# A change to a kernel

A Trainium2 kernel in raw Bass. Each change is traced through the code before it is run; then its result is given, and at the end why.

## The inputs

From the reference program:

~~~python
D_MODEL = 1024
BATCH = 1
SEQ = 256
DEPTH = 1
D_MIX = D_MODEL
ATTN_HEAD_DIM = 64
ATTN_HEADS = (D_MIX // 2) // ATTN_HEAD_DIM
ATTN_KV_HEADS = 2
ATTN_WIDTH = ATTN_HEADS * ATTN_HEAD_DIM
ATTN_KV_WIDTH = ATTN_KV_HEADS * ATTN_HEAD_DIM
WINDOW = 128
BLOCK = 128
ROPE_THETA = 10000.0
GLA_HEADS = 4
GLA_WIDTH = D_MIX - ATTN_WIDTH
GLA_DV = GLA_WIDTH // GLA_HEADS
GLA_DK = GLA_DV // 2
GLA_QK_WIDTH = GLA_HEADS * GLA_DK
GLA_GATE_RANK = 16
GLA_GATE_TAU = 16.0
GLA_CHUNK = 64
D_FF = 2816
PLE_DIM = 256
EPS = 1e-6
IN_SIZES = (ATTN_WIDTH, ATTN_KV_WIDTH, ATTN_KV_WIDTH,
            GLA_QK_WIDTH, GLA_QK_WIDTH, GLA_WIDTH, GLA_GATE_RANK, GLA_WIDTH)
D_IN = sum(IN_SIZES)
DEPTH_2 = 2
N_AB_LAYERS = (DEPTH_2 + 1) // 2
N_C_LAYERS = DEPTH_2 // 2
M_HEADS = 4
M_QK_DIM = 64
M_V_DIM = 128
M_CHUNK = 64
GATE_SOFTCAP = 15.0
G_HEADS = 4
G_K_DIM = 128
G_V_DIM = 128
G_CHUNK = 64
SHORT_CONV = 4
C_HEADS = 8
C_K_DIM = D_MODEL // C_HEADS
C_V_DIM = D_MODEL // C_HEADS
C_CHUNK = 32
def setup_inputs(seed=0):
    out = dict(first_inputs(seed))
    for name, value in second_inputs(seed + 1).items():
        if name != "x":
            out[name + "_2"] = value
    return out
def setup_inputs(seed=0):
    import zlib
    import numpy as np
    out = dict(_drawn_inputs(seed))
    spreads = {}
    factors = {'q_norm': 6.104,
     'k_norm': 5.215,
     'attn_sinks': 31.34,
     'ple_gate_norm': 3.801,
     'ffn_conv_b_2': 2.739}
    for name, (base, spread) in spreads.items():
        noise = np.random.default_rng([zlib.crc32(name.encode()), seed]).standard_normal(out[name].shape)
        drawn = base * np.exp(spread * noise) if base else spread * noise
        out[name] = __import__('jax').numpy.asarray(drawn.astype(out[name].dtype))
    for name, factor in factors.items():
        out[name] = (out[name] * factor).astype(out[name].dtype)
    return out
~~~

## The kernel

This version passes the check below. Parts that the changes do not touch are left out, as marked.

~~~python
from contextlib import ExitStack
import numpy as np
import concourse.bass as bass
from concourse import mybir
F32 = mybir.dt.float32
F32R = mybir.dt.float32r
U32 = mybir.dt.uint32
ALU = mybir.AluOpType
ACT = mybir.ActivationFunctionType
AX_X = mybir.AxisListType.X
P = 128
SEQ = 256
NT = SEQ // P
D = 1024
KC = D // P
F = 2816
FC = F // P
GROUP = 256
GROUPS = F // GROUP
BANK = 512
# ... lines 21 to 25 left out
PARTS = [("ffn0", 3 * GROUPS), ("mix0", 10), ("mix0o", 4), ("ffn1", 3 * GROUPS), ("emb", 1), ("ple", 4),
         ("ab", 15), ("abo", 4), ("ffn2", 3 * GROUPS), ("hg", 16), ("hgo", 4), ("ffn3", 3 * GROUPS)]
# ... lines 28 to 30 left out
def shape_constants():
# ... lines 32 to 39 left out
    ang = (np.arange(SEQ, dtype=np.float32)[:, None] * freq[None, :]).reshape(NT, P, 32)
# ... lines 41 to 49 left out
class Steps:
    def __init__(self, nc, ctx, numbered):
        self.nc, self.ctx, self.numbered = nc, ctx, numbered
        self.sems, self.count, self.made = {}, {}, {}
# ... lines 54 to 57 left out
    def did(self, engine, name):
        assert name not in self.made, name
        self.count[engine] = self.count.get(engine, 0) + 1
        self.made[name] = (f"{engine}_done", self.count[engine])
# ... lines 62 to 67 left out
def build(nc, A, out, numbered, stop=None):
    const_at, _ = shape_constants()
    ctx = ExitStack()
    with ctx:
        steps = Steps(nc, ctx, numbered)
        after = steps.after
        def sb(name, shape, dt=F32):
            return ctx.enter_context(nc.sbuf_tensor(name, shape, dt))
        def sem(name):
            return ctx.enter_context(nc.semaphore(name))
# ... lines 78 to 80 left out
        xh = sb("xh", [P, KC, SEQ], F32R)
        xl = sb("xl", [P, KC, SEQ], F32R)
        hidh = sb("hidh", [P, 2, 2, SEQ], F32R)
        hidl = sb("hidl", [P, 2, 2, SEQ], F32R)
# ... lines 85 to 90 left out
        psum = ctx.enter_context(nc.psum_tensor("psum", [P, 8, BANK], F32))
# ... lines 92 to 100 left out
        def bank(b, a=0, n=BANK):
            return psum[:, b, a:a + n]
# ... lines 103 to 107 left out
        cg = arena[:, 2048:4096].rearrange("p (a g c t) -> p a g c t", a=2, g=2, c=2)
# ... lines 109 to 111 left out
        taps = sb("taps", [P, 2, 4, 2 * FC])
# ... lines 113 to 120 left out
        conv_mid = sem("conv_mid")
        conv_one = sem("conv_one")
        conv_all = sem("conv_all")
# ... lines 124 to 183 left out
        def sp_ffn(sp, n):
# ... lines 185 to 191 left out
            s += 3 * (GROUPS - 3)
            for m in (0, 1):
                sp_gate_up(sp, s + 2 * m, 0, n, GROUPS - 2 + m)
            for m in range(3):
                sp_down(sp, s + 4 + m, 0, n, GROUPS - 3 + m)
        def ffn_loop(eng, body):
            body(0)
            with eng.Fori(1, GROUPS // 2 - 1) as i:
# ... lines 200 to 218 left out
        def three(pe_out, sh, sl, mh, ml, start, stop):
            nc.tensor.matmul(pe_out, sh, mh, start=start, stop=False, skip_group_check=True)
            nc.tensor.matmul(pe_out, sh, ml, start=False, stop=False, skip_group_check=True)
            return nc.tensor.matmul(pe_out, sl, mh, start=False, stop=stop, skip_group_check=True)
# ... lines 223 to 239 left out
        def act_rstds(act, name, r, total, count):
            nc.scalar.activation(r, total, ACT.Ln, scale=1.0 / count, bias=eps_col).then_inc(*steps.did("act", f"{name}.log"))
            act.wait_ge(*after(f"{name}.log"))
            nc.scalar.activation(r, r, ACT.Exp, scale=-0.5).then_inc(*steps.did("act", name))
        def pool_rstd(pool, name, total, n, count, scratch):
            nc.gpsimd.tensor_scalar(scratch, total, 1.0 / count, EPS, ALU.mult, ALU.add)\
# ... lines 246 to 269 left out
        def act_squares(act, src, total, t, b, done):
            nc.scalar.activation(cut(nrm, t, b), src, ACT.Square, scale=float(D) ** -0.5, accum_out=total[:, 2 * t + b:2 * t + b + 1])\
                .then_inc(*steps.did("act", done))
# ... lines 273 to 497 left out
                    pe_idle_products(pe, 6, 4)
                piece(0, 1)
                pe.wait_ge(*after(f"{X}.xl01"))
                piece(0, 2)
            first, second = IDLE_BANK.get(X, (4, 4))
            pe_idle_products(pe, IDLE_TURN.get(X, 0), first)
            pe_turn_second(pe, X)
            pe_idle_products(pe, IDLE_TURNED.get(X, 0), second)
            if piece:
                piece(0, 3)
                for k in range(4):
                    if k % 2 == 0:
                        wait_turned(pe, X, k // 2)
                    piece(1, k)
        def wait_turned(pe, X, b):
            pe.wait_ge(*after(f"{X}.xl1{b}"))
        def pe_piece(pe, p, hi, lo, start, i=0, tile=None):
            pe.wait_ge(lo_done, p + 1 + 2 * RING * i)
            wh, wl = weights(p, 1, D)
            for t, b in BANKS:
                if tile in (None, t):
                    tok, col = slice(t * P, t * P + P), slice(b * BANK, b * BANK + BANK)
                    last = three(bank(2 * t + b), hi[:, tok], lo[:, tok], wh[:, 0, col], wl[:, 0, col], start=start, stop=False)
            if tile != 0:
                last.then_inc(used, 1)
        def pe_last_pieces(pe, X, p, parts, split=(), ready={}):
            following = dict(steps_of).get(X)
            early = EARLY_TURN.get(X) if following else None
            rest = [n for n in range(len(parts)) if n not in split]
            order = [(0, b, n) for b in range(2) for n in split]
            order += [(0, b, n) for b in range(2) for n in rest]
            order += [(1, b, n) for b in range(2) for n in range(len(parts))]
            waited = set()
            for t, b, n in order:
                if n not in waited:
                    waited.add(n)
                    if n in ready:
                        pe.wait_ge(*ready[n])
                    pe.wait_ge(lo_done, p + n + 1)
                if (t, b, n) == (1, 1, early):
                    pe_turn_first(pe, following)
                hi, lo = parts[n]
                tok, col = slice(t * P, t * P + P), slice(b * BANK, b * BANK + BANK)
                wh, wl = weights(p + n, 1, D)
                last = three(bank(2 * t + b), hi[:, tok], lo[:, tok], wh[:, 0, col], wl[:, 0, col],
                             start=False, stop=(n == len(parts) - 1))
                if (t, b) == (1, 1):
                    last.then_inc(used, 1)
                elif n == len(parts) - 1:
                    last.then_inc(*steps.did("pe", f"{X}.acc{t}{b}"))
        def pe_out(pe, part, k, tile=None):
            if k == 0 and tile is None:
                wait_turned(pe, part, 0)
            pe_piece(pe, 2 * first_slot[part] + k, xh[:, k, :], xl[:, k, :], k == 0, tile=tile)
        def pe_out_last(pe, part):
            wait_turned(pe, part, 1)
            first = 4
            for k in range(4, first):
                pe_out(pe, part, k)
            pe_last_pieces(pe, part, 2 * first_slot[part] + first, [(xh[:, k, :], xl[:, k, :]) for k in range(first, 8)])
        def pe_unit(pe, p, rows=(), columns=(), shape=(4, 512), which=(0, 1, 2, 3), tile=None):
            for k in which:
                pe.wait_ge(lo_done, p + k + 1)
                wh, wl = weights(p + k, shape[0] // 2, shape[1])
                for kk in range(2):
                    kc = 2 * k + kk
                    for c0, c1, outs, starts in rows:
                        for t in range(NT) if tile is None else (tile,):
                            tok = slice(t * P, t * P + P)
                            last = three(outs[t], xh[:, kc, tok], xl[:, kc, tok], wh[:, kk, c0:c1], wl[:, kk, c0:c1],
                                         start=(kc == 0 and starts[t]), stop=(kc == KC - 1))
                    for c0, o, starts in columns:
                        c1 = c0 + o.shape[0]
                        last = three(o, wh[:, kk, c0:c1], wl[:, kk, c0:c1], xh[:, kc, :], xl[:, kc, :],
                                     start=(kc == 0 and starts), stop=(kc == KC - 1))
                if tile != 0:
                    last.then_inc(used, 1)
        def out_splits(split, eng, part, which):
            for k in which:
                split(eng, 2 * first_slot[part] + k, (2, D))
# ... lines 578 to 583 stand in the diff
            for k in range(4):
                if isinstance(g, int) and g == 0 and k % 2 == 0:
                    wait_turned(pe, f"ffn{n}", k // 2)
                pe.wait_ge(lo_done, p + k + 1 + 2 * RING * i)
                wh, wl = weights(p + k, 2, 512)
                for kk in range(2):
                    kc = 2 * k + kk
# ... lines 591 to 599 stand in the diff
            for c in range(2):
                pe_piece(pe, p + c, hidh[:, q, c, :], hidl[:, q, c, :], False, i)
        def pe_ffn(pe, n):
            X = f"ffn{n}"
            p = 2 * first_slot[X]
            pe_between(pe, X)
            pe_gate_up(pe, n, 0, 0, p, 0)
            for b in range(4):
                nc.tensor.matmul(bank(b), zero_r[:, :], xh[:, 0:2, :], start=True, stop=True, skip_group_check=True)
            def body(i):
                for half in range(2):
                    q = p + 4 + 6 * half
                    pe_gate_up(pe, n, i * 2 + half + 1, (half + 1) % 2, q, i)
                    pe_down(pe, n, i * 2 + half, half, q + 4, i)
            ffn_loop(pe, body)
            b = tail_at(p)
            for m in range(2):
                pe_gate_up(pe, n, GROUPS - 2 + m, 1 - m, b + 4 * m, 0)
            pe_down(pe, n, GROUPS - 3, 0, b + 8, 0)
            pe.wait_ge(hid_lo, n * GROUPS + GROUPS - 1)
            if n == 1:
                pe_turn_p(pe)
            pe_last_pieces(pe, X, b + 10, [(hidh[:, q, c, :], hidl[:, q, c, :]) for q in (1, 0) for c in range(2)],
                           split=(0, 1), ready={2: (hid_lo, n * GROUPS + GROUPS)})
        def tail_at(p):
            return p + 4 + 6 * (GROUPS - 3)
        def act_hidden(act, n, g, q, p, i):
            G0 = n * GROUPS
            first = isinstance(g, int) and g == 0
            act.wait_ge(used, p + 2 * RING * i - (0 if first else 2))
            if n < 2:
                nc.scalar.activation(sg[:, q], psum[:, 4 + 2 * q:6 + 2 * q, 0:256], ACT.Silu).then_inc(sg_ready, 1)
                return
# ... lines 633 to 642 stand in the diff
        def dve_hidden(dve, n, g, q, i):
            G0 = n * GROUPS
            if n < 2:
                dve.wait_ge(sg_ready, g + G0 + 1)
# ... lines 647 to 665 stand in the diff
            if not (isinstance(g, int) and g < 2):
                act.wait_ge(used, p - 6 + 2 * RING * i)
            nc.scalar.activation(hidh[:, q], hp[:, q], ACT.Copy).then_inc(hid_hi, 1)
        def dve_hid_lo(dve, n, g, q):
            dve.wait_ge(hid_hi, g + n * GROUPS + 1)
            nc.vector.tensor_tensor(hidl[:, q], hp[:, q], hidh[:, q].bitcast(F32), ALU.subtract).then_inc(hid_lo, 1)
        def act_ffn(act, n, following):
            p = 2 * first_slot[f"ffn{n}"]
            def body(i):
                for half in range(2):
                    q, g = p + 4 + 6 * half, i * 2 + half
                    early = 4 if isinstance(g, int) and g == 0 else 2
                    for k in range(early):
                        split_hi(act, q + k, i=i)
                    act_hidden(act, n, g, half, q, i)
                    for k in range(early, 4):
                        split_hi(act, q + k, i=i)
                    act_hid_hi(act, n, g, half, q, i)
                    for k in range(4, 6):
                        split_hi(act, q + k, shape=(2, D), i=i)
            ffn_loop(act, body)
            b, g = tail_at(p), GROUPS - 1
            tail_splits = lambda *which: [split_hi(act, b + k) for k in which]
            tail_splits(0, 1)
            act_hidden(act, n, g - 2, 0, b, 0)
            tail_splits(2, 3)
            act_hid_hi(act, n, g - 2, 0, b, 0)
            tail_splits(4, 5, 6, 7)
            act_hidden(act, n, g - 1, 1, b + 6, 0)
            act_hid_hi(act, n, g - 1, 1, b + 6, 0)
            tail_splits(8, 9, 10, 11, 12)
            act_hidden(act, n, g, 0, b + 10, 0)
            tail_splits(13)
            act_hid_hi(act, n, g, 0, b + 16, 0)
            first_pieces(split_hi, act, following, (0, 1))
            if n == 1:
                act_turn_p(act)
        def dve_ffn(dve, n, following):
            p = 2 * first_slot[f"ffn{n}"]
            def body(i):
                for half in range(2):
                    q, g = p + 4 + 6 * half, i * 2 + half
                    early = 4 if isinstance(g, int) and g == 0 else 2
                    for k in range(early):
                        split_lo(dve, q + k, i=i)
                    dve_hidden(dve, n, g, half, i)
                    for k in range(early, 4):
                        split_lo(dve, q + k, i=i)
                    dve_hid_lo(dve, n, g, half)
                    for k in range(4, 6):
                        split_lo(dve, q + k, shape=(2, D), i=i)
            ffn_loop(dve, body)
            b, g = tail_at(p), GROUPS - 1
            tail_splits = lambda *which: [split_lo(dve, b + k) for k in which]
            tail_splits(0, 1)
            dve_hidden(dve, n, g - 2, 0, 0)
            tail_splits(2, 3)
            dve_hid_lo(dve, n, g - 2, 0)
            tail_splits(4, 5, 6, 7)
            dve_hidden(dve, n, g - 1, 1, 0)
            dve_hid_lo(dve, n, g - 1, 1)
            tail_splits(8, 9, 10, 11, 12)
            dve_hidden(dve, n, g, 0, 0)
            tail_splits(13)
            dve_hid_lo(dve, n, g, 0)
            first_pieces(split_lo, dve, following, (0, 1))
            if n == 1:
                dve_turn_p(dve)
        def rows(a):
            return a.rearrange("p (b n) -> p b n", b=2)
        def more_pieces(split, eng, st):
            if st in ("ple", "ab"):
                first_pieces(split, eng, st, (4, 5))
        def first_pieces(split, eng, st, which):
            for k in which if st in stages else ():
                if st in ("ple", "ab"):
                    first, shape = (2 * first_slot["emb"], (2, D)) if st == "ple" else (2 * first_slot["ab"], (8, 16))
                    split(eng, first + k, shape if k < 2 else (4, 512) if st == "ab" else (2, D))
                else:
                    split(eng, 2 * first_slot[st] + k)
# ... lines 746 to 793 left out
        def pe_a_proj(pe):
# ... lines 795 to 801 left out
            pe_unit(pe, piece_at(X, 2), columns=[(0, bank(5, 0, 256), True), (128, bank(5, 256, 256), False),
                                                 (256, psum[0:16, 6, 0:256], True)], shape=(4, 272))
        def act_a_rows(act):
            act.wait_ge(used, piece_at("mix0", 2))
            sq = sqa.rearrange("p (t n) -> p t n", t=NT)
            nc.scalar.activation(sq[:, :, 0:512], psum[:, 0:2, :], ACT.Square).then_inc(*steps.did("act", "a.sq"))
            nc.scalar.activation(sq[:, :, 512:640], psum[:, 2:4, 0:128], ACT.Square).then_inc(*steps.did("act", "a.sk"))
            nc.scalar.activation(av, psum[:, 2:4, 128:256], ACT.Copy).then_inc(*steps.did("act", "a.v"))
# ... lines 810 to 818 left out
        def dve_a_rows(dve):
# ... lines 820 to 822 left out
            nc.vector.tensor_tensor(kn.rearrange("p (t k d) -> p t k d", t=2, k=2),
                                    psum[:, 2:4, 0:128].rearrange("p t (k d) -> p t k d", k=2),
                                    r[:, :, 8:10].unsqueeze(3).broadcast_to([P, 2, 2, 64]), ALU.mult)\
                .then_inc(*steps.did("dve", "a.kn"))
            nc.vector.tensor_tensor(qn.rearrange("p (t k d) -> p t k d", t=2, k=8),
                                    psum[:, 0:2, :].rearrange("p t (k d) -> p t k d", k=8),
# ... lines 829 to 870 left out
        def act_a_turned(act):
            act.wait_ge(*after("a.T"))
            nc.scalar.activation(rows(qT), psum[:, 0:2, :], ACT.Copy).then_inc(*steps.did("act", "a.qT"))
# ... lines 874 to 984 left out
        def dve_g_k(dve):
            dve.wait_ge(used, piece_at("mix0", 3))
            nc.vector.tensor_copy(gk, bank(5)).then_inc(*steps.did("dve", "g.k"))
            nc.vector.tensor_copy(glrT, psum[0:16, 6, 0:256]).then_inc(*steps.did("dve", "g.rT"))
# ... lines 989 to 1088 left out
        def dve_g_put(dve, s):
# ... lines 1090 to 1092 left out
            if n == 0:
                nc.vector.tensor_copy(g_cross, psum[:, b:b + 2, 0:256]).then_inc(*steps.did("dve", "g.put0"))
# ... lines 1095 to 1097 left out
            at, new = g_at.rearrange("p q n -> p (q n)"), psum[:, b:b + 2, :].rearrange("p q n -> p (q n)")
# ... lines 1099 to 1152 left out
        def act_g_square(act):
            act.wait_ge(*after("g.O"))
            nc.scalar.activation(osq.rearrange("p (t n) -> p t n", t=NT), psum[:, 4:6, :], ACT.Square)\
                .then_inc(*steps.did("act", "g.osq"))
        def dve_g_out(dve):
# ... lines 1158 to 1161 left out
            nc.vector.tensor_tensor(sil, psum[:, 4:6, :], sil, ALU.mult).then_inc(*steps.did("dve", "g.og"))
# ... lines 1163 to 1283 left out
        def pe_ple(pe):
            pe.wait_ge(*after("emb.xl"))
            p = 2 * first_slot["emb"]
            for c in range(2):
                pe.wait_ge(lo_done, p + c + 1)
                wh, wl = weights(p + c, 1, D)
                for t, b in BANKS:
                    tok, col = slice(t * P, t * P + P), slice(b * BANK, b * BANK + BANK)
                    last = three(bank(4 + 2 * t + b), xh[:, 4 + c, tok], xl[:, 4 + c, tok], wh[:, 0, col], wl[:, 0, col],
# ... lines 1293 to 1296 left out
        def made(t):
            return psum[:, 4 + 2 * t:6 + 2 * t, :]
# ... lines 1299 to 1362 left out
        def dve_conv_rest(dve, name):
            b = conv_banks(name)
            for k in (2, 1, 0):
                dve.wait_ge(*after(f"{name}.c{k + 1}"))
                lag = 3 - k
                for c in range(4):
                    y = Y[name][:, c * 256 + lag:c * 256 + 256]
                    last = nc.vector.scalar_tensor_tensor(y, bank(b[c // 2], (c % 2) * 256, 256 - lag), conv_tap(name, k, c), y,
# ... lines 1371 to 1375 left out
        def pe_ab_first(pe):
            def piece(t, k):
                if k == (0 if t else 2):
                    if t == 1:
                        wait_turned(pe, "ab", 1)
                    for m in range(2):
                        pe.wait_ge(lo_done, ab_p["small"] + m + 1)
                        wh, wl = weights(ab_p["small"] + m, 4, 16)
                        for kk in range(4):
                            kc = 4 * m + kk
                            tok = slice(t * P, t * P + P)
                            last = three(bank(7, t * 16, 16), xh[:, kc, tok], xl[:, kc, tok], wh[:, kk, :], wl[:, kk, :],
                                         start=(kc == 0 and t == 0), stop=(kc == KC - 1))
# ... lines 1389 to 1429 left out
        def pe_gate_sums(pe):
# ... lines 1431 to 1446 left out
            pe.wait_ge(*after("gate.col"))
# ... lines 1448 to 1452 left out
        def dve_gate_rows(dve):
            dve.wait_ge(*after("gate.col"))
            dve.wait_ge(*after("gate.rowm"))
            c, x4 = by_t(gcum), mE.rearrange("p (k n) -> p k n", k=4)
            r4 = psum[:, 4:6, :].rearrange("p b (k n) -> p (b k) n", k=2)
# ... lines 1458 to 1461 left out
        def dve_delta_exponents(dve):
# ... lines 1463 to 1465 left out
            nc.vector.tensor_tensor(heads4(dE0), psum[:, 6:8, :].rearrange("p t (k d) -> p t k d", k=4),
# ... lines 1467 to 1489 left out
        def dve_m_v(dve):
            dve.wait_ge(used, ab_p["mv"] + 4)
            dve.wait_ge(*after("gate.ei"))
            nc.vector.tensor_tensor(heads4(mvE), psum[:, 0:2, :].rearrange("p t (k d) -> p t k d", k=4), spread_heads(gei), ALU.mult)\
# ... lines 1494 to 1527 left out
        def dve_m_out(dve):
# ... lines 1529 to 1536 left out
            nc.vector.tensor_tensor(m4, psum[:, 2:4, :].rearrange("p t (k d) -> p t k d", k=4), spread_heads(m_den), ALU.mult)\
# ... lines 1538 to 1556 left out
        def act_row_squares(act, name, sq):
            act.wait_ge(*after(f"{name}.R"))
            b = ROW_BANKS[name]
            nc.scalar.activation(by_t(sq), psum[:, b:b + 2, :], ACT.Square).then_inc(*steps.did("act", f"{name}.sq"))
# ... lines 1561 to 1563 left out
        def dve_row_scale(dve, name, dst, r, ready, done):
# ... lines 1565 to 1567 left out
            nc.vector.tensor_tensor(heads4(dst), psum[:, b:b + 2, :].rearrange("p t (k d) -> p t k d", k=4), spread_heads(r), ALU.mult)\
                .then_inc(*steps.did("dve", done))
        def pool_delta(pool):
            for name, ss, count, r in (("m", m_ss, P, m_r), ("dk", k_ss, 1, k_r), ("dq", q_ss, 1, q_r)):
                pool.wait_ge(*after(f"{name}.ss"))
                pool_rstd(pool, f"{name}.rr", ss, 8, count, r)
# ... lines 1574 to 1577 left out
            for name, a, at, done in (("m.sig", arena[:, 9216:10240], 0, "m.sigg"), ("d.gate", gtmp, 512, "ab.last")):
                pool.wait_ge(*after(name))
                nc.gpsimd.tensor_tensor(by_t(a), by_t(a), g[:, at:at + 512].unsqueeze(1).broadcast_to([P, NT, 512]), ALU.mult)\
                    .then_inc(*steps.did("pool", done))
# ... lines 1582 to 1603 left out
        def dve_delta_matrices(dve):
            dve.wait_ge(*after("dE"))
            def decayed(name, b, dst):
                dve.wait_ge(*after(f"{name}.p"))
                nc.vector.tensor_tensor(by_t(dst), psum[:, b:b + 2, :], by_t(dE), ALU.mult).then_inc(*steps.did("dve", name))
# ... lines 1609 to 1629 left out
        def act_delta_start(act):
            for name, dst, b in (("dN", dN, 0), ("dX", dX, 4)):
                act.wait_ge(*after(f"{name}.T"))
                nc.scalar.activation(by_t(dst), psum[:, b:b + 2, :], ACT.Copy).then_inc(*steps.did("act", name))
# ... lines 1634 to 1779 left out
        def act_ab(act):
# ... lines 1781 to 1812 left out
            nc.scalar.activation(by_t(arena[:, 9216:10240]), psum[:, 6:8, :], ACT.Sigmoid).then_inc(*steps.did("act", "m.sig"))
            S("dg", (2,))
            for name, dst, b in (("kT2", kT2, 4), ("kbT", kbT, 6), ("qT2", qT2, 2)):
                act.wait_ge(*after(f"{name}.T"))
                nc.scalar.activation(rows(dst), psum[:, b:b + 2, :], ACT.Copy).then_inc(*steps.did("act", name))
# ... lines 1818 to 1822 left out
            nc.scalar.activation(by_t(gtmp), psum[:, 6:8, :], ACT.Silu).then_inc(*steps.did("act", "d.gate"))
# ... lines 1824 to 1833 left out
        def dve_ab(dve):
# ... lines 1835 to 1842 left out
            nc.vector.tensor_copy(gcum, bank(7, 0, 16)).then_inc(*steps.did("dve", "gate.col"))
# ... lines 1844 to 1895 left out
        HW = 4 * SEQ
# ... lines 1897 to 1905 left out
        wide2 = lambda b: psum[:, b:b + 2, :].rearrange("p b n -> p (b n)")
# ... lines 1907 to 1929 left out
        def act_h_forget(act, u):
# ... lines 1931 to 1938 left out
            for x in range(4):
                t = slice(x * SEQ, x * SEQ + SEQ)
                col = slice(4 * u + x, 4 * u + x + 1)
                nc.scalar.activation(hb[u][:, t], hb[u][:, t], ACT.Ln, scale=rest[:, col], bias=lb[:, col])\
                    .then_inc(*steps.did("act", f"hf{u}.ln{x}"))
        def dve_h_key(dve, u):
            dve.wait_ge(*after(f"hf{u}.k"))
            dve.wait_ge(*after("lb.rest"))
            for x in range(4):
                t = slice(x * SEQ, x * SEQ + SEQ)
                last = nc.vector.tensor_scalar(hk[u][:, t], hk[u][:, t], rest[:, 4 * u + x:4 * u + x + 1], None, ALU.mult)
            last.then_inc(*steps.did("dve", f"hk{u}"))
        def dve_h_decay(dve, u, x):
            dve.wait_ge(*after(f"hf{u}.ln{x}"))
            t = slice(x * SEQ, x * SEQ + SEQ)
            nc.vector.tensor_tensor_scan(hb[u][:, t], ones.broadcast_to([P, SEQ]), hb[u][:, t], 0.0, ALU.mult, ALU.add)\
# ... lines 1955 to 1959 left out
        def act_h_v(act, u):
# ... lines 1961 to 1963 left out
            nc.scalar.activation(mix[:, :, 512 * u:512 * u + 512], psum[:, b:b + 2, :], ACT.Copy, scale=float(P) ** -0.5)\
                .then_inc(*steps.did("act", f"hv{u}"))
        def act_h_gate(act, u):
# ... lines 1967 to 1971 left out
            nc.scalar.activation(by_t(h_sil[u]), psum[:, b:b + 2, :], ACT.Silu).then_inc(*steps.did("act", f"hs{u}"))
# ... lines 1973 to 2051 left out
        def act_h_square(act, u):
            act.wait_ge(*after(f"h{u}.O"))
            b = O_BANK[u]
            nc.scalar.activation(by_t(h_sq[u]), psum[:, b:b + 2, :], ACT.Square).then_inc(*steps.did("act", f"ho{u}.sq"))
# ... lines 2056 to 2063 left out
        def dve_h_out_gain(dve, u):
# ... lines 2065 to 2067 left out
            nc.vector.tensor_tensor(mix[:, :, 512 * u:512 * u + 512], psum[:, b:b + 2, :],
# ... lines 2069 to 2219 left out
        def pool_params(pool):
            loads = [(const[:, P:], A["const"][:, P:])]
            for l in range(2):
                w = A["ffn_conv_w_2"][l].rearrange("k (c n) -> (k c) n", n=P)
                loads.append((staged[0:4 * FC, 2 * l, :], w[0:4 * FC]))
                loads.append((staged[0:2 * FC, 2 * l + 1, :], w[4 * FC:6 * FC]))
                loads.append((staged[2 * FC:4 * FC, 2 * l + 1, :], A["ffn_conv_b_2"][l].rearrange("(c n) -> c n", n=P)))
# ... lines 2227 to 2241 left out
        def pe_params(pe):
            pe.wait_ge(params, PARAMS)
            for b in range(5):
                n = 4 * FC if b < 4 else 82
                last = nc.tensor.transpose(bank(6 + b // 4, (b % 4) * P, n), staged[0:n, b, :], ident[0:n, 0:n])
            last.then_inc(*steps.did("pe", "params.T"))
        def dve_params(dve):
            dve.wait_ge(*after("params.T"))
            for l in range(2):
                for b in range(2):
                    nc.vector.tensor_copy(taps[:, l, 2 * b:2 * b + 2, :],
                                          bank(6, (2 * l + b) * P, 4 * FC).rearrange("p (k c) -> p k c", k=2))
# ... lines 2254 to 2360 left out
def kernel(**inputs):
# ... lines 2362 to 2367 left out
    def program(numbered):
# ... lines 2369 to 2371 left out
        out = nc.dram_tensor("out_0", (1, SEQ, D), F32, kind="ExternalOutput").ap()
# ... lines 2373 to 2377 left out
~~~

## The check

Each version is built for the chip and then run in the instruction-level simulator with its race detector on. The run must end, and the outputs must be finite and agree with the reference within bounds. A version can fail by a data race, a semaphore race, a deadlock, NaN or inf, wrong values, a read of memory that it has not written, or a refusal by the build. The simulator fills memory that was never written with NaN and refuses most reads of bytes that still belong to an earlier tile. The race detector takes semaphore waits and drains, with what follows from them, as order. Queue order serves between TensorE's matmuls and transposes, except in the row-tile case below; on another engine it does not order a compute instruction's write after an earlier compute instruction's read, whatever the distance. It also counts as data races, when nothing orders them, two engines on one PSUM bank and 32-partition quadrant, reads included; two matmuls from different row tiles of one tiling mode into one bank and quadrant; and two Pool instructions in which different Q7 cores both read or both write the same 16 partitions, the cores being counted from each operand's start partition. A wait on an engine's compute instruction covers its earlier compute instructions. Most reads of SBUF or PSUM bytes last written under another tensor's name are refused, padding included.

## Change 1, to the kernel above

~~~diff
--- before.py
+++ after.py
@@ -578,6 +578,8 @@
         def splits(split, eng, p, shape=(4, 512), which=(0, 1, 2, 3)):
             for k in which:
                 split(eng, p + k, shape)
+        def gate_or_up(n, q, j, c):
+            return psum[:, 4 + 2 * q + c, 256 * j:256 * j + 256] if n < 2 else psum[:, 4 + 2 * q + j, 256 * c:256 * c + 256]
         def pe_gate_up(pe, n, g, q, p, i):
             if not isinstance(g, int) or n * GROUPS + g >= 2:
                 pe.wait_ge(hid_lo, g + n * GROUPS - 1)
@@ -591,9 +593,9 @@
                     for c in range(2):
                         for j in range(2):
                             col = slice(256 * j + 128 * c, 256 * j + 128 * c + 128)
-                            last = three(psum[:, 4 + 2 * q + c, 256 * j:256 * j + 256], wh[:, kk, col],
+                            last = three(gate_or_up(n, q, j, c), wh[:, kk, col],
                                          wl[:, kk, col], xh[:, kc, :], xl[:, kc, :],
-                                         start=(kc == 0 and j == 0), stop=(kc == KC - 1))
+                                         start=(kc == 0 and (j if n < 2 else c) == 0), stop=(kc == KC - 1))
                 last.then_inc(used, 1)
         def pe_down(pe, n, g, q, p, i):
             pe.wait_ge(hid_lo, g + n * GROUPS + 1)
@@ -633,10 +635,10 @@
             for j in range(2):
                 for c in range(2):
                     f = g * 2 + (FC * j + c)
-                    last = nc.scalar.activation(cg[:, q, j, c, :], psum[:, 4 + 2 * q + c, 256 * j:256 * j + 256],
+                    last = nc.scalar.activation(cg[:, q, j, c, :], gate_or_up(n, q, j, c),
                                                 ACT.Identity, scale=tap(n, 2, f), bias=tap(n, 3, f))
-            last.then_inc(conv_mid, 1)
-            act.wait_ge(conv_all, g + (G0 - 2 * GROUPS) + 1)
+                last.then_inc(conv_mid, 1)
+            act.wait_ge(conv_all, 2 * g + 2 * (G0 - 2 * GROUPS) + 1)
             nc.scalar.activation(sg[:, q], cg[:, q, 0], ACT.Silu).then_inc(sg_ready, 1)
         def tap(n, k, f):
             return taps[:, n - 2, k, bass.ds(f, 1)]
@@ -647,19 +649,21 @@
                 nc.vector.tensor_tensor(hp[:, q], psum[:, 4 + 2 * q:6 + 2 * q, 256:512], sg[:, q], ALU.mult)\
                     .then_inc(hp_ready, 1)
                 return
-            dve.wait_ge(conv_mid, g + (G0 - 2 * GROUPS) + 1)
-            for k, done in ((1, conv_one), (0, conv_all)):
-                if k == 0:
-                    dve.wait_ge(conv_one, g + (G0 - 2 * GROUPS) + 1)
-                lag = 2 - k
-                for j in range(2):
+            for j in range(2):
+                count = 2 * g + 2 * (G0 - 2 * GROUPS) + j + 1
+                dve.wait_ge(conv_mid, count)
+                for k, done in ((1, conv_one), (0, conv_all)):
+                    if k == 0:
+                        dve.wait_ge(conv_one, count)
+                    lag = 2 - k
                     for c in range(2):
                         y = cg[:, q, j, c, lag:SEQ]
                         last = nc.vector.scalar_tensor_tensor(
-                            y, psum[:, 4 + 2 * q + c, 256 * j:256 * j + SEQ - lag], tap(n, k, g * 2 + (FC * j + c)), y,
+                            y, gate_or_up(n, q, j, c)[:, 0:SEQ - lag], tap(n, k, g * 2 + (FC * j + c)), y,
                             ALU.mult, ALU.add)
-                last.then_inc(done, 1)
+                    last.then_inc(done, 1)
             dve.wait_ge(sg_ready, g + G0 + 1)
+            dve.wait_ge(conv_all, 2 * g + 2 * (G0 - 2 * GROUPS) + 2)
             nc.vector.tensor_tensor(hp[:, q], cg[:, q, 1], sg[:, q], ALU.mult).then_inc(hp_ready, 1)
         def act_hid_hi(act, n, g, q, p, i):
             act.wait_ge(hp_ready, g + n * GROUPS + 1)
~~~

### Trace

1. Hunks in order.
 - New helper `gate_or_up(n, q, j, c)`: for n < 2 it returns bank 4+2q+c, columns 256j; for n >= 2 it returns bank 4+2q+j, columns 256c.
 - `pe_gate_up`: destination through the helper; `start` keyed on j for n < 2 and on c for n >= 2.
 - `act_hidden` (n >= 2): source through the helper; `conv_mid` incremented once per j; the `conv_all` wait is now 2g + 2(G0 - 2*GROUPS) + 1.
 - `dve_hidden` (n >= 2): j becomes the outer loop; `conv_mid`, `conv_one` and `conv_all` are counted per j; a new `conv_all` wait precedes the product into `hp`.

2. PSUM layout, n < 2. With n = 0, q = 0 the helper gives bank 4 for c=0 and bank 5 for c=1, gate in columns 0:256 and up in 256:512. Those are the old expressions, and `start` reduces to `kc == 0 and j == 0`. The readers `psum[:, 4 + 2 * q:6 + 2 * q, 0:256]` and `256:512` still match. ffn0 and ffn1 are unchanged.

3. Layout, n >= 2, q = 0. Gate (j=0) sits in bank 4, up (j=1) in bank 5, and c selects the half. Each AP is [128, 256] fp32, 1 KiB inside one 2 KiB bank. For q = 1 the banks are 6 and 7. The stationary slice `256 * j + 128 * c` is unchanged, so gate weights go to the gate bank. ScalarE and VectorE are the only consumers on these branches and both use the helper.

4. Does a second `start` wipe a neighbour's partial sum? The Trainium skill's PSUM page says that a first matmul clears the written bits over the whole 2 KiB bank in the quadrants written. Order at kc = 0: (c0,j0) starts bank 4, (c0,j1) starts bank 5, (c1,j0) goes to bank 4 columns 256:512 without start, (c1,j1) to bank 5 likewise. Each bank gets exactly one start, first in that bank. Columns 256:512 find clear bits and overwrite on their first product; the second and third products of `three` accumulate. At kc = 1..7 there is no start at all. Both halves of both banks hold full sums; with j still as the key (c1,j0) would have wiped bank 4, and it does not.

5. ScalarE, n = 2, g = 0, q = 0. It waits on `used`, reads bank 4 twice (j=0) into `cg[:,0,0,0]` and `cg[:,0,0,1]`, and the second read sets `conv_mid` to 1. Then it reads bank 5 twice and sets `conv_mid` to 2. The `last.then_inc` is inside the j loop after the c loop, so there are two increments per group.

6. VectorE, same group. j=0: count = 1, wait `conv_mid` >= 1, read bank 4 for k=1, `conv_one` = 1, wait 1, k=0 pass, `conv_all` = 1. j=1: count = 2, wait `conv_mid` >= 2, bank 5, `conv_one` = 2, `conv_all` = 2.
 Can both engines touch one bank at once? While VectorE reads bank 4, ScalarE may read bank 5. The PSUM page says that different banks run clean. VectorE enters bank 5 only after ScalarE's last bank 5 read. Each wait covers the earlier c=0 activation too. The overlap is confined to separate banks.

7. Middle trip, n = 2, g = 5 (i = 2, half = 1, q = 1). Earlier groups made 10 increments. VectorE waits for 11 and 12; ScalarE waits `conv_all` >= 11, which is the sixth group's j=0. First group of n = 3: 2*(33-22) = 22, VectorE waits 23 and 24; ffn2 with eleven groups leaves exactly 22. Last, g = 10, n = 3: 43 and 44, ScalarE 43. All increments of each semaphore in the printed lines come from one engine, so a threshold names one increment. Any uses in the left-out lines cannot be checked.

8. `sg` is Silu of `cg[:, q, 0]`. ScalarE's threshold of 2g+1 covers j=0, k=0 for both c, since the increment rides on the c=1 instruction. Does it race with VectorE still in j=1? That writes `cg[:, q, 1]` only, a disjoint half of the arena slice. No overlap exists.

9. The product reads `cg[:, q, 1]` and `sg`. Formerly ScalarE's wait for the whole convolution, passed on through `sg_ready`, covered the j=1 writes. Now `sg_ready` covers only j=0. The added `dve.wait_ge(conv_all, ... + 2)` closes this gap: at g = 0 it waits for 2, the j=1, k=0 completion.
 Within each j, k=0 rereads y after k=1 wrote it; the `conv_one` wait at the same count orders that.

10. Reuse of buffers two groups later. `cg[:, 0]` is rewritten by ScalarE in g = 2. `act_hid_hi` for g = 0 and g = 1 precedes that and waits `hp_ready`; the g = 0 product follows `sg_ready` and both `conv_all` increments. So all VectorE accesses, and ScalarE's own Silu read, are finished and ordered. `sg` is protected by the same chain.
 PE: for g = 2, `pe_gate_up` waits `hid_lo` >= g + n*GROUPS - 1, hence group 0's `hidl`, which follows `hp` and so both `conv_mid` waits. Every read of banks 4 and 5 precedes PE's overwrite.

11. Cycle? ScalarE issues both j activations before waiting on `conv_all`; VectorE needs only `conv_mid` for j=0. VectorE's wait for `sg_ready` comes after its own convolutions. No cycle appears, in the tail either, where the call order is unchanged.

12. Build legality. `gate_or_up(...)[:, 0:SEQ - lag]` slices the last dim of a two-dim AP to 255 or 254 columns, identical to the old range. q is a Python integer everywhere. `2 * g` on a loop expression has a relative in `2 * RING * i`, and `g * 2` already scales the compound expression for taps. One PSUM input per VectorE instruction remains; `y` and the tap are in SBUF.

13. Weighing: no fault was found. The riskiest new access is the read of `cg[:, q, 1]` in the product, no longer covered by `sg_ready`, closed by the new `conv_all` wait at +2. Next comes the ScalarE/VectorE overlap, closed by the bank change with its c-keyed `start`. The remaining doubt is the left-out users of these semaphores and expression handling in the loop. The forecast is a pass.

Verdict before the run: it passes the check (chance of passing: 93 in 100).

### Result

The version passed the check.

## Why change 1 passed

A near version failed with a data race:

~~~text
PsumBankConflict: PSUM bank conflict (core 0): DVE READ(psum) and the earlier Activation READ(psum) both use PSUM bank 4, partitions 0-31, and nothing orders them: the earlier instruction is Activation instruction #458 and engine DVE is only synchronized with Activation instructions through #457.
Prior Instruction I-1864 : ACT Activation out=[dt.float32@arena_set+2560:[[13824, 128], [1, 256]]] in=[dt.float32@psum_set+2304:[[4096, 128], [1, 256]], dt.float32@taps_set+154:[[352, 128], [1, 1]], dt.float32@taps_set+110:[[352, 128], [1, 1]], 0] func=ActivationFunctionType.Identity 
[cut]
~~~

From that version to this one:

~~~diff
--- before.py
+++ after.py
@@ -579,4 +579,6 @@
             for k in which:
                 split(eng, p + k, shape)
+        def gate_or_up(n, q, j, c):
+            return psum[:, 4 + 2 * q + c, 256 * j:256 * j + 256] if n < 2 else psum[:, 4 + 2 * q + j, 256 * c:256 * c + 256]
         def pe_gate_up(pe, n, g, q, p, i):
             if not isinstance(g, int) or n * GROUPS + g >= 2:
@@ -592,7 +594,7 @@
                         for j in range(2):
                             col = slice(256 * j + 128 * c, 256 * j + 128 * c + 128)
-                            last = three(psum[:, 4 + 2 * q + c, 256 * j:256 * j + 256], wh[:, kk, col],
+                            last = three(gate_or_up(n, q, j, c), wh[:, kk, col],
                                          wl[:, kk, col], xh[:, kc, :], xl[:, kc, :],
-                                         start=(kc == 0 and j == 0), stop=(kc == KC - 1))
+                                         start=(kc == 0 and (j if n < 2 else c) == 0), stop=(kc == KC - 1))
                 last.then_inc(used, 1)
         def pe_down(pe, n, g, q, p, i):
@@ -634,5 +636,5 @@
                 for c in range(2):
                     f = g * 2 + (FC * j + c)
-                    last = nc.scalar.activation(cg[:, q, j, c, :], psum[:, 4 + 2 * q + c, 256 * j:256 * j + 256],
+                    last = nc.scalar.activation(cg[:, q, j, c, :], gate_or_up(n, q, j, c),
                                                 ACT.Identity, scale=tap(n, 2, f), bias=tap(n, 3, f))
                 last.then_inc(conv_mid, 1)
@@ -658,5 +660,5 @@
                         y = cg[:, q, j, c, lag:SEQ]
                         last = nc.vector.scalar_tensor_tensor(
-                            y, psum[:, 4 + 2 * q + c, 256 * j:256 * j + SEQ - lag], tap(n, k, g * 2 + (FC * j + c)), y,
+                            y, gate_or_up(n, q, j, c)[:, 0:SEQ - lag], tap(n, k, g * 2 + (FC * j + c)), y,
                             ALU.mult, ALU.add)
                     last.then_inc(done, 1)
~~~

Each `conv_mid` increment now covers only one j, so VectorE may convolve j=0 while ScalarE still reads j=1. That is safe only if the two halves lie in different PSUM banks. For n >= 2, `gate_or_up` returns `psum[:, 4 + 2 * q + j, 256 * c:256 * c + 256]`, so with q=0 the gate fills bank 4 and up fills bank 5.

The near version had the same counts but kept `psum[:, 4 + 2 * q + c, 256 * j:256 * j + SEQ - lag]`. Its message names ScalarE's read at `psum_set+2304`. Since 2304 = 4*512 + 256, this is bank 4, columns 256:512, which is j=1, c=0. VectorE was synchronized only through instruction #457, likely the j=0 activation carrying the increment, and the conflicting read was #458. The VectorE instruction is not printed in full; it is likely a j=0 read of bank 4.

The rule comes from the message and the Trainium skill's PSUM page: two engines on one bank and quadrant need an order, reads included.

The matmul side moves too: `(j if n < 2 else c) == 0` gives each bank one start, on the first matmul into it. Reading `cg[:, q, 1]` is closed by the new `conv_all` wait at +2, since `sg_ready` now follows only the j=0 convolution.

On a chip. No chip run of this version is shown, and a pass in the simulator leaves that open.

The trace in hindsight. The forecast was right. Step 6 decided it: separate banks for the overlapping j halves. Steps 4 and 9 closed the start flag and the early `sg_ready`.

Step 12 is false in "identical to the old range": the counts, 255 and 254, match, but for n >= 2 with j != c the bank and columns differ, and that move is the protection. The counts of step 7 recount correctly: 11 and 12 at g=5 of ffn2, 22 at its end, 23 and 24, then 43 and 44.

The pass settles for the simulator the doubts about left-out users of the semaphores and about `2 * g` in the loop; both rested on unprinted lines or builder behaviour.

To carry over. When a semaphore is split so that a second engine starts on half of a PSUM result, check that each half fills its own bank, and that `start` and every later wait follow the new split.
